# A change to a kernel

A Trainium2 kernel in raw Bass. Each change is traced through the code before it is run; then its result is given, and at the end why.

## The inputs

From the reference program:

~~~python
D_MODEL = 1024
BATCH = 1
SEQ = 512
DEPTH = 1
CTX_LEN = 256
GRID_W = 64
N_MIXERS = 3
ALPHA = (2 * DEPTH) ** 0.25
BETA = (8 * DEPTH) ** -0.25
LN_EPS = 1e-6
RMS_EPS = 1e-6
N_MOD = 6
FFN_HIDDEN = -(-8 * D_MODEL // (3 * 256)) * 256
POOL_WINDOWS = (2, 4, 8, 16)
N_POOL_GROUPS = len(POOL_WINDOWS)
POOL_GROUP_DIM = D_MODEL // N_POOL_GROUPS
HGRN_HEAD_DIM = 128
HGRN_HEADS = D_MODEL // HGRN_HEAD_DIM
HGRN_CHUNK = 64
NA_HEAD_DIM = 64
NA_HEADS = D_MODEL // NA_HEAD_DIM
NA_ROWS = 8
NA_COLS = 16
NA_QBLOCK = 16
NA_KBAND = 32
N_POOL_LAYERS = len(range(0, DEPTH, N_MIXERS))
N_HGRN_LAYERS = len(range(1, DEPTH, N_MIXERS))
N_NA_LAYERS = len(range(2, DEPTH, N_MIXERS))
DEPTH_2 = 2
N_MIXERS_2 = 2
N_MLA_LAYERS = (DEPTH_2 + 1) // N_MIXERS_2
N_HYENA_LAYERS = DEPTH_2 // N_MIXERS_2
MLA_HEADS = 8
QK_NOPE_DIM = 128
QK_ROPE_DIM = 64
V_HEAD_DIM = 128
Q_LORA_RANK = 384
KV_LORA_RANK = 256
MLA_IN_DIM = Q_LORA_RANK + KV_LORA_RANK + QK_ROPE_DIM
ROPE_THETA = 10000.0
def setup_inputs(seed=0):
    out = dict(first_inputs(seed))
    for name, value in second_inputs(seed + 1).items():
        if name != "x":
            out[name + "_2"] = value
    return out
def setup_inputs(seed=0):
    import zlib
    import numpy as np
    out = dict(_drawn_inputs(seed))
    spreads = {}
    factors = {'pool_scale': 8.0,
     'mla_g_q_2': 8.0,
     'mla_g_kv_2': 8.0,
     'hy_freq_2': 3.381,
     'ln2_g_2': 2.762,
     'hy_d_bias_2': 2.853,
     'ln2_b_2': 5.025}
    for name, (base, spread) in spreads.items():
        noise = np.random.default_rng([zlib.crc32(name.encode()), seed]).standard_normal(out[name].shape)
        drawn = base * np.exp(spread * noise) if base else spread * noise
        out[name] = __import__('jax').numpy.asarray(drawn.astype(out[name].dtype))
    for name, factor in factors.items():
        out[name] = (out[name] * factor).astype(out[name].dtype)
    return out
~~~

## The kernel

This version passes the check below. Parts that the changes do not touch are left out, as marked.

~~~python
import math
from contextlib import ExitStack
import numpy as np
import concourse.bass as bass
from concourse import mybir
F32 = mybir.dt.float32
F32R = mybir.dt.float32r
I32 = mybir.dt.int32
ACT = mybir.ActivationFunctionType
ALU = mybir.AluOpType
AX_X = mybir.AxisListType.X
P = 128
T = 512
D = 1024
KD = D // P
# ... lines 16 to 18 left out
HEADS, NOPE, ROPE, VD = 8, 128, 64, 128
RQ, RKV = 384, 256
KQ, KKV = RQ // P, RKV // P
# ... lines 22 to 55 left out
FFNS = (("up_1", "down_1", None), ("up_2", "down_2", "conv0"), ("up_3", "down_3", "conv1"))
class Signals:
    def __init__(self, new):
        self.w_landed = [new("w_landed_even"), new("w_landed_odd")]
        self.w_hi = new("w_hi")
        self.w_lo = new("w_lo")
# ... lines 62 to 64 left out
        self.x_in = new("x_in")
        self.x_tok_in = new("x_tok_in")
        self.band_in = new("band_in")
# ... lines 68 to 73 left out
        self.dve_self = new("dve_self")
# ... lines 75 to 81 stand in the diff
        self.affine = new("affine")
        self.mlp = new("mlp")
        self.sin_arg = new("sin_arg")
        self.hid = new("hid")
# ... lines 86 to 88 left out
        self.taps = new("taps")
        self.decayed = new("decayed")
        self.flt_hi = new("flt_hi")
        self.flt_lo = new("flt_lo")
# ... lines 93 to 97 left out
        self.pooled = new("pooled")
# ... lines 99 to 104 left out
        self.x_ready = new("x_ready")
        self.x_sum = new("x_sum")
        self.ln_mean = new("ln_mean")
        self.ln_centred = new("ln_centred")
        self.ln_square = new("ln_square")
        self.sq_added = new("sq_added")
        self.y_sum = new("y_sum")
        self.ln_shift = new("ln_shift")
        self.ln_turned = new("ln_turned")
# ... lines 114 to 174 left out
        self.odd_part = new("odd_part")
# ... lines 176 to 191 left out
        self.nc, self.at = nc, at
# ... lines 193 to 196 left out
class Buffers:
    def __init__(self, nc, ctx):
        self.ps = ctx.enter_context(nc.psum_tensor("ps", [P, 8, 512], F32))
        low = -(-nc.sbuf_base // 64) * 64
        sb = Place(nc, low)
        self.X = sb("x_residual", [P, KD, T])
# ... lines 203 to 205 left out
        self.WH = sb("w_hi", [P, 2, CHUNK], F32R)
        self.WL = sb("w_lo", [P, 2, CHUNK], F32R)
        self.PV = sb("params", [P, N_PARAMS])
        self.MOD = sb("mod_x", [P, 48])
        self.AFF = sb("affine", [P, 7, 2, KD])
        self.ident = sb("identity", [P, P])
        self.mean_w = sb("mean_weights", [P, P])
# ... lines 213 to 215 left out
        self.x_sum = sb("x_sum", [P, T])
        self.minus_half = sb("minus_half", [P, 4])
        norm_at = sb.at
        sb = Place(nc, norm_at)
        self.sq = sb("n_squares", [P, 4, T])
        self.sq_sum = sb("n_sum_of_squares", [P, T])
        self.val = sb("n_values", [P, KD, T])
        stage_at = sb.at
        sb = Place(nc, stage_at)
# ... lines 225 to 230 left out
        sb = Place(nc, norm_at)
        self.band = sb("pool_band", [P, 12, BAND])
# ... lines 233 to 239 stand in the diff
        self.fws = sb("fw23_bias_freq", [HY_W, 2 * HY_W + 4])
        self.fsd = sb("fw_out_sum_diff", [P, 2, 2, D])
        self.decay = sb("decay", [P, 4, T])
        self.flt = sb("filter_taps", [P, 4, T])
        odd_at = sb.at
        self.odd = sb("odd_spectrum", [P, 2, T])
        self.kspec = sb("filter_spectra", [P, 2, 4, T])
# ... lines 247 to 252 stand in the diff
        self.red = sb("sin_turns", [HY_W, T])
# ... lines 254 to 256 left out
        sb = Place(nc, norm_at)
        self.QH = sb("q_hi", [P, 6, T], F32R)
        self.QL = sb("q_lo", [P, 6, T], F32R)
        sb.at = max(sb.at, stage_at)
# ... lines 261 to 282 left out
        sb = Place(nc, heads_at)
# ... lines 284 to 286 left out
        sb = Place(nc, norm_at)
# ... lines 288 to 290 left out
        sb.at = max(sb.at, stage_at)
# ... lines 292 to 296 left out
        sb = Place(nc, y_at)
# ... lines 298 to 301 left out
        at, n = PARAMS[name]
# ... lines 303 to 305 left out
        at, n = PARAMS[name]
        return self.PV[:, at:at + n]
    def mod(self, i):
        return self.MOD[:, 8 * i:8 * i + 8]
    def norms(self):
        AFF, par_all = self.AFF, self.par_all
        return (
# ... lines 313 to 316 left out
            (EPS_2, (par_all("a_g1"), par_all("a_b1")), (ALPHA_2, AFF[:, 6, 1, :])),
# ... lines 318 to 335 stand in the diff
def unit_parts(v):
    return v // 4, v % 4 // 2, v % 2
def dft_block(kind, parity, k, f):
    return ((kind * 2 + parity) * 2 + k) * 2 + f
def down_tile(S, f, m):
    if m % 4 == 3:
# ... lines 342 to 348 stand in the diff
    def mark(self, instruction):
        instruction.then_inc(self.sem, 1)
        self.n += 1
        return self.n
def tensor_program(PE, B, S):
    ps, AH, AL = B.ps, B.AH, B.AL
    def mm3(o, lh, ll, rh, rl, start, stop, **kw):
        PE.matmul(o, lh, rh, start=start, stop=False, **kw)
        PE.matmul(o, lh, rl, start=False, stop=False, **kw)
        return PE.matmul(o, ll, rh, start=False, stop=stop, **kw)
# ... lines 359 to 367 left out
    def two_behind_norm(c, i):
        blocks = [chunk(c), chunk(c + 1)]
        behind = 3
        for k in range(KD + behind):
            for bank, at in ((0, k), (1, k - behind)):
                if 0 <= at < KD:
# ... lines 374 to 376 left out
                    ins = mm3(ps[:, bank, :], wh[:, at, :], wl[:, at, :], AH[:, at, :], AL[:, at, :],
# ... lines 378 to 405 stand in the diff
        bank = 5 if parity else 4 + 2 * f
        if group == 0:
            PE.wait_ge(S.bfly, 4 * v) if v else None
        if group == 3:
            PE.wait_ge(S.odd_copied, 2 * v + 1)
# ... lines 411 to 423 stand in the diff
            if k >= 2:
# ... lines 425 to 429 left out
            ins.then_inc(S.pooled, 1)
    def pool_linear(cc, v):
        wh, wl = chunk(cc)
        for m in range(4):
# ... lines 434 to 439 left out
            else:
                PE.wait_ge(S.x_ready, tile - 1)
# ... lines 442 to 449 left out
                ins.then_inc(S.pool_done, 1)
# ... lines 451 to 457 stand in the diff
        for k in range(KD):
            PE.wait_ge(S.ln_square, k + 1)
            square = B.sq[:, k, :] if k < 4 else B.val[:, k, :]
# ... lines 461 to 463 left out
        ins.then_inc(S.ln_turned, 1)
    def start():
        PE.wait_ge(S.hy_small_in, 48)
        PE.matmul(ps[0:HY_W, 0, :], B.fw1[:, :], B.zt[:, :], start=True, stop=True).then_inc(S.mlp, 1)
        PE.wait_ge(S.silu_c, 1)
        mod_tiles(0, 4)
        PE.wait_ge(S.consts_made, 5)
        for layer in range(2):
# ... lines 472 to 486 stand in the diff
                        PE.wait_ge(S.diff, 8)
                    elif v in (3, 4):
                        PE.wait_ge(S.x_ready, 4 * v - 8)
# ... lines 490 to 498 stand in the diff
                pool_linear(v - 2, v)
            elif v == 4:
                first_norm_mean()
# ... lines 502 to 507 stand in the diff
            ins = PE.matmul(ps[:, 7, 4 * slot + q:4 * slot + q + 1], data[:, q * P:(q + 1) * P], B.mean_w[:, 0:1],
                            start=(start and q == 0), stop=False, skip_group_check=True)
        return ins
# ... lines 511 to 515 left out
        ins.then_inc(S.ln_rstd, 1)
# ... lines 517 to 534 stand in the diff
            wh, wl = chunk(FIRST_CHUNK[name] + m)
            if m in (4, 5):
                PE.wait_ge(S.x_ready, 8 * i + m - 3)
            for k in range(KD):
                if m == 0 and i == 4:
# ... lines 540 to 547 stand in the diff
    def ffn(f, i):
        up, down, conv = FFNS[f]
        layer = f - 1
# ... lines 551 to 570 left out
        after = i + 1
        for m in range(KD):
            if m >= 2:
                PE.wait_ge(S.x_ready, 8 * after + m - 1)
            for k in range(KF):
# ... lines 576 to 578 left out
                if m == 0:
# ... lines 580 to 587 stand in the diff
                    ins.then_inc(S.w_used, 1)
                elif k == KF - 1:
                    ins.then_inc(S.down_done, 1)
    def attention():
        base = FIRST_CHUNK["mla_in"]
        def sum_squares(m):
            bank, first = (6, m == 0) if m < KQ else (7, m == KQ)
# ... lines 595 to 623 left out
        for g in range(N_GROUPS):
# ... lines 625 to 660 left out
            slot = (c + 5) % 2
# ... lines 662 to 672 left out
            def score(h, q):
                rows = slice((h % 2) * ROPE, (h % 2) * ROPE + ROPE)
# ... lines 675 to 706 left out
    def hyena():
# ... lines 708 to 714 left out
        def turn_z(half):
# ... lines 716 to 724 left out
            for q in range(4):
                for m in range(4):
                    zt_ = B.U[:, 4 * n + m, :].rearrange("p (t two) -> p two t", two=2)
                    src = zt_[:, q // 2, (q % 2) * P:(q % 2 + 1) * P]
                    ins = PE.transpose(ps[:, 4 + q, m * P:(m + 1) * P], src, B.ident[:, :])
                ins.then_inc(S.z_turned, 1)
        def forward(half, f):
            first = 4 if f == 0 else 0
# ... lines 733 to 743 left out
        def invert(half):
            PE.wait_ge(S.minus_part, 4 * half + 6 if half < 3 else 16)
            PE.wait_ge(S.plus_part, 4 * half + 6 if half < 3 else 16)
            for f in range(2):
                s = 2 * half + f
                PE.wait_ge(S.prod_lo, 4 * s + 4)
                high, low = product_slot(B, s)
# ... lines 751 to 789 left out
def product_slot(B, s):
    slot = s % 3
    return (B.YH[:, slot], B.YL[:, slot]) if slot < 2 else (B.AH[:, 0:4, :], B.AL[:, 0:4, :])
def scalar_program(SC, B, S):
    ps, X, AH = B.ps, B.X, B.AH
    def w_hi(c):
        if c >= N_CHUNKS:
            return
        if c >= 2:
            SC.wait_ge(S.w_used, c - 1)
        SC.wait_ge(S.w_landed[c % 2], 16 * (c // 2 + 1))
        SC.activation(B.WH[:, c % 2, :], B.WR[:, c % 2, :], ACT.Copy).then_inc(S.w_hi, 1)
    def start():
# ... lines 803 to 812 stand in the diff
        SC.activation(B.c_row[:, :], B.c_row[:, :], ACT.Silu).then_inc(S.silu_c, 1)
        SC.wait_ge(S.consts_made, 5)
        for layer in range(3):
            SC.wait_ge(S.sin_arg, layer + 1)
            SC.activation(B.hidn[0:HY_W, :], B.flt[0:HY_W, 0, :], ACT.Sin).then_inc(S.hid, 1)
# ... lines 818 to 826 stand in the diff
        def odd_part(v, f):
            SC.wait_ge(S.spectrum, 4 * v + (1, 4)[f])
            if v:
                SC.wait_ge(S.bfly, 4 * v)
            SC.activation(B.odd[:, f, :], ps[:, 5, :], ACT.Copy).then_inc(S.odd_copied, 1)
        def pool_parts(cc):
            for a in range(4):
                k = 4 * cc + a
                if cc == 0:
                    SC.wait_ge(S.diff, k + 1)
                    SC.activation(B.hx[:, k, :], B.hx[:, k, :], ACT.Identity,
                                  bias=B.MOD[:, k:k + 1]).then_inc(S.diff_whole, 1)
                else:
                    SC.wait_ge(S.w_used, 1)
                SC.wait_ge(S.diff_whole, k + 1)
# ... lines 842 to 859 stand in the diff
                    SC.activation(B.hx[:, k, :], B.hx[:, k, :], ACT.Identity,
                                  bias=B.MOD[:, k:k + 1]).then_inc(S.diff_whole, 1)
            elif v == 2:
# ... lines 863 to 868 left out
            elif v == 5:
                for k in range(KD):
                    SC.wait_ge(S.ln_centred, k + 1)
                    SC.activation(B.sq[:, k, :] if k < 4 else B.val[:, k, :], X[:, k, :],
                                  ACT.Square).then_inc(S.ln_square, 1)
    def square(i, k):
        if k < LEAD:
            SC.wait_ge(S.ln_centred, KD + LEAD * (i - 1) + k + 1)
# ... lines 877 to 883 stand in the diff
        if i:
            square(i, 7)
            if AFTER_NORM[i] is not None:
                w_hi(FIRST_CHUNK[AFTER_NORM[i]] + 1)
        if to_a is None:
            for k in range(KD):
                SC.wait_ge(S.ln_scaled, 8 * i + k + 1)
                SC.activation(X[:, k, :], B.val[:, k, :], ACT.Identity,
                              bias=keep[1][:, k:k + 1]).then_inc(S.ln_keep, 1)
            return
        own_gain = i == 0
        for k in range(KD + 1):
            if k < KD:
                SC.wait_ge(S.ln_scaled, 8 * i + k + 1)
                if i == 0 and k == 4:
                    SC.wait_ge(S.spectrum, 32)
                SC.activation(AH[:, k, :], B.val[:, k, :], ACT.Identity,
                              bias=to_a[1][:, k:k + 1]).then_inc(S.ln_hi, 1)
            if k and not own_gain:
                SC.activation(X[:, k - 1, :], B.val[:, k - 1, :], ACT.Identity, scale=keep[0],
                              bias=keep[1][:, k - 1:k]).then_inc(S.ln_keep, 1)
        if own_gain:
            for k in range(KD):
                SC.wait_ge(S.ln_scaled_x, k + 1)
                SC.activation(X[:, k, :], X[:, k, :], ACT.Identity,
                              bias=keep[1][:, k:k + 1]).then_inc(S.ln_keep, 1)
    def ffn(f):
        up, down, conv = FFNS[f]
        layer = f - 1
        base = FIRST_CHUNK[up]
        def first(j):
# ... lines 915 to 1027 left out
    def hyena():
# ... lines 1029 to 1055 left out
        def prod_hi(half, f):
            s = 2 * half + f
            high, _ = product_slot(B, s)
# ... lines 1059 to 1094 left out
def gpsimd_program(GP, B, S):
    own = Chain(S.pool_self)
    def w_lo(c):
        GP.wait_ge(S.w_hi, c + 1)
        GP.tensor_tensor(B.WL[:, c % 2, :], B.WR[:, c % 2, :], f32(B.WH[:, c % 2, :]),
                         ALU.subtract).then_inc(S.w_lo, 1)
# ... lines 1101 to 1106 left out
    def start():
        cleared = own.mark(GP.memset(B.fsd[:, :, :, :], 0.0))
        GP.wait_ge(S.fw_out_in, 16)
        GP.wait_ge(S.pool_self, cleared)
        for order in range(2):
            for kind, op in enumerate((ALU.add, ALU.subtract)):
                GP.tensor_tensor(B.fsd[0:HY_W, kind, order, :], B.fwo[:, order, 0], B.fwo[:, order, 1],
                                 op).then_inc(S.fw_sums, 1)
# ... lines 1115 to 1122 stand in the diff
            for a in range(4):
                k = 4 * cc + a
# ... lines 1125 to 1142 stand in the diff
        if i and AFTER_NORM[i] is not None:
            w_lo(FIRST_CHUNK[AFTER_NORM[i]] + 1)
    def ffn(f):
        up, down, _ = FFNS[f]
# ... lines 1147 to 1197 left out
def vector_program(VE, B, S):
    ps, X, AH, AL = B.ps, B.X, B.AH, B.AL
    own = Chain(S.dve_self)
    def after(t):
        VE.wait_ge(S.dve_self, t)
# ... lines 1203 to 1209 left out
    def start():
        VE.memset(B.ones[:, :], 1.0).then_inc(S.consts_made, 1)
        VE.memset(B.minus_half[:, :], -0.5).then_inc(S.consts_made, 1)
        VE.memset(B.mean_w[:, :], 1.0 / D).then_inc(S.consts_made, 1)
        VE.memset(B.lead_w[:, :], 1.0 / (LEAD * P)).then_inc(S.consts_made, 1)
        VE.memset(B.hidn[:, :], 0.0).then_inc(S.consts_made, 1)
# ... lines 1216 to 1238 stand in the diff
                own.mark(VE.tensor_tensor(B.mod(g), B.mod(g), par_all("mod_b")[:, 8 * g:8 * g + 8], ALU.add))
            after(own.n)
            if step == 0:
                VE.tensor_scalar(AFF[:, 0, 0, :], B.mod(1), 1.0, None, ALU.add).then_inc(S.affine, 1)
            elif step == 1:
                own.mark(VE.tensor_tensor(AFF[:, 0, 1, :], B.mod(2), par_all("pool_scale"), ALU.mult))
            elif step == 2:
                after(own.mark(VE.tensor_scalar(AFF[:, 1, 1, :], B.mod(4), 1.0, None, ALU.add)))
                own.mark(VE.tensor_tensor(AFF[:, 1, 0, :], par_all("ln_g0"), AFF[:, 1, 1, :], ALU.mult))
                after(own.mark(VE.tensor_tensor(AFF[:, 1, 1, :], par_all("ln_b0"), AFF[:, 1, 1, :], ALU.mult)))
# ... lines 1249 to 1256 stand in the diff
        own.mark(VE.tensor_scalar(AFF[:, 2, 0, :], par_all("ln_g0"), ALPHA_1, None, ALU.mult))
# ... lines 1258 to 1261 left out
        for layer in range(3):
            VE.wait_ge(S.mlp, layer + 1)
            arg = B.flt[0:HY_W, 0, :]
            at = 2 * HY_W
# ... lines 1266 to 1281 stand in the diff
                VE.wait_ge(S.odd_copied, 2 * v + f + 1)
                VE.wait_ge(S.spectrum, 4 * v + (2, 3)[f])
                if v >= 2:
                    VE.wait_ge(S.spec_out[kind], 32 * (v // 2))
                VE.tensor_tensor(B.kspec[:, f, 2 * kind, :], ps[:, 4 + 2 * f, :], B.odd[:, f, :],
# ... lines 1287 to 1302 stand in the diff
                    VE.wait_ge(S.pool_in, k + 1)
                    VE.scalar_tensor_tensor(out=B.hx[:, k, :], in0=ps[:, POOL_BANKS[k], :],
                                            scalar=AFF[:, 0, 0, k:k + 1], in1=B.hx[:, k, :], op0=ALU.mult,
                                            op1=ALU.subtract).then_inc(S.diff, 1)
            elif v in (2, 3):
                cc = v - 2
                for m in range(4 * cc, 4 * cc + 4):
# ... lines 1310 to 1314 left out
                    VE.scalar_tensor_tensor(out=X[:, m, :], in0=ps[:, POOL_BANKS[m], :], scalar=AFF[:, 0, 1, m:m + 1],
                                            in1=X[:, m, :], op0=ALU.mult, op1=ALU.add).then_inc(S.x_ready, 1)
# ... lines 1317 to 1323 stand in the diff
        norm(0, lambda: butterfly(7))
    def norm(i, amid=None):
        eps, to_a, keep = B.norms()[i]
        var, d2, sums = B.stat[:, 0, :], B.stat[:, 1, :], B.stat[:, 2:4, :].rearrange("p a b -> p (a b)")
        def shifted(k):
            return own.mark(VE.tensor_tensor(X[:, k, :], X[:, k, :], ps[:, 6, :], ALU.subtract))
        marks = {}
        if i:
            VE.wait_ge(S.ln_shift, i)
            marks[0] = shifted(0)
            VE.wait_ge(S.ln_turned, i + 1)
            after(own.mark(VE.tensor_copy(sums, ps[:, 7, 0:8])))
            after(own.mark(VE.tensor_tensor(d2, B.stat[:, 3, :], B.stat[:, 3, :], ALU.mult)))
            VE.scalar_tensor_tensor(out=var, in0=B.stat[:, 2, :], scalar=eps, in1=d2, op0=ALU.add,
                                    op1=ALU.subtract).then_inc(S.ln_stat, 1)
            for k in range(1, 4):
                marks[k] = shifted(k)
        VE.wait_ge(S.ln_rstd, i + 1)
        gain, bias = to_a if to_a is not None else keep
        def scaled(k, columns, dst):
            return VE.scalar_tensor_tensor(out=dst, in0=X[:, k, :], scalar=columns[:, k:k + 1], in1=ps[:, 3, :],
                                           op0=ALU.mult, op1=ALU.mult)
        def low(k):
            VE.wait_ge(S.ln_hi, 8 * i + k + 1)
            VE.scalar_tensor_tensor(out=AL[:, k, :], in0=B.val[:, k, :], scalar=bias[:, k:k + 1],
                                    in1=f32(AH[:, k, :]), op0=ALU.add, op1=ALU.subtract).then_inc(S.ln_lo, 1)
        early = 0 if i == 0 else 4
        for k in range(KD + 1):
            if amid is not None and k == 4:
                low(3)
                amid()
            if k < KD:
                if i:
                    after(marks[k])
                scaled(k, gain, B.val[:, k, :]).then_inc(S.ln_scaled, 1)
            if k < early:
                marks[k + 4] = shifted(k + 4)
                if to_a is not None:
                    low(k)
            elif k > early and to_a is not None and not (i == 0 and k == 4):
                low(k - 1)
        if i == 0:
            for k in range(KD):
                scaled(k, keep[0], X[:, k, :]).then_inc(S.ln_scaled_x, 1)
    def gather(i, done, banks, factor=None):
        def add(m):
            VE.wait_ge(*done(m))
            return VE.scalar_tensor_tensor(out=X[:, m, :], in0=ps[:, banks[m], :],
                                           scalar=1.0 if factor is None else factor[:, m:m + 1], in1=X[:, m, :],
                                           op0=ALU.mult, op1=ALU.add).then_inc(S.x_ready, 1)
# ... lines 1374 to 1380 stand in the diff
        for m in range(LEAD):
            add(m)
            if m:
                VE.wait_ge(S.x_ready, 8 * i + m + 1)
# ... lines 1385 to 1387 left out
                if m == LEAD - 1:
                    ins.then_inc(S.x_sum, 1)
# ... lines 1390 to 1392 left out
        for k in range(KD):
            ins = VE.tensor_tensor(X[:, k, :], X[:, k, :], ps[:, 6, :], ALU.subtract)
            if k < LEAD:
                ins.then_inc(S.ln_centred, 1)
# ... lines 1397 to 1399 left out
        add(5)
        for k in range(1, 6):
# ... lines 1402 to 1410 stand in the diff
        return VE.scalar_tensor_tensor(out=dst[:, 0:T - 1], in0=ps[:, bank, 1:T], scalar=B.par(name, k + 2),
                                       in1=dst[:, 0:T - 1], op0=ALU.mult, op1=ALU.add)
    def ffn(f, i):
        up, down, conv = FFNS[f]
        layer = f - 1
        base = FIRST_CHUNK[up]
        def first(j):
# ... lines 1418 to 1455 left out
        after(own.mark(VE.scalar_tensor_tensor(out=B.turns, in0=angle, scalar=-1.0, in1=angle,
                                               op0=ALU.mult, op1=ALU.max)))
# ... lines 1458 to 1537 left out
    def hyena():
# ... lines 1539 to 1569 left out
        def products(half, f):
# ... lines 1571 to 1580 left out
            _, low = product_slot(B, s)
# ... lines 1582 to 1586 left out
            for i, (part, dst) in enumerate(PRODUCT_SUMS):
                VE.wait_ge(S.prod_hi, 4 * s + i + 1)
                high, _ = product_slot(B, s)
# ... lines 1590 to 1594 left out
        def gates(half):
            order, n = divmod(half, 2)
# ... lines 1597 to 1636 left out
def sync_program(SP, B, S, a, out):
    def fetch(c):
        if c >= 2:
            SP.wait_ge(S.w_lo, c - 1)
        SP.dma_start(B.WR[:, c % 2, :], a["w_stream"][c]).then_inc(S.w_landed[c % 2], 16)
    def fetches(low, high):
# ... lines 1643 to 1652 stand in the diff
            SP.wait_ge(S.bfly, 4 * v + 2 * f + 2)
            SP.dma_start(a["spectra"][order, n, f, :, 2 * kind:2 * kind + 2, :],
                         B.kspec[:, f, 2 * kind:2 * kind + 2, :]).then_inc(S.spec_out[kind], 16)
    SP.dma_start(B.PV[:, :], a["params"]).then_inc(S.params_in, 16)
# ... lines 1657 to 1670 stand in the diff
            SP.dma_start(B.decay[:, :, :], a["decay"][1]).then_inc(S.decay_in[1], 16)
# ... lines 1672 to 1679 stand in the diff
    SP.dma_start(B.swap[:, :], a["rope_swap"]).then_inc(S.rope_in, 16)
    SP.dma_start(B.rc[:, :], a["rope_consts"]).then_inc(S.rope_in, 16)
    SP.dma_start(B.posi, a["positions"].broadcast_to([P, T])).then_inc(S.rope_in, 16)
    base_h = FIRST_CHUNK["hy_in"]
    fetches(base + 4, base_h + 6)
    SP.wait_ge(S.ln_shift, 3)
    for t, name in enumerate(("dft_fwd", "dft_inv")):
        SP.dma_start(B.raw_tabs[:, t, :], a[name].rearrange("p a b -> p (a b)")).then_inc(S.tables_in, 16)
    SP.wait_ge(S.ln_keep, 32)
# ... lines 1689 to 1713 left out
        S = Signals(lambda name: ctx.enter_context(nc.semaphore("s_" + name)))
        B = Buffers(nc, ctx)
        B.a = a
# ... lines 1717 to 1723 left out
def shape_constants():
    f32 = np.float32
    order = time_order()
# ... lines 1727 to 1729 left out
    for kind, fn in enumerate((np.cos, np.sin)):
# ... lines 1731 to 1744 left out
    decay = np.exp(-t * deltas).astype(f32)
    bands_of = []
    for tile in (0, 1, 3):
        cols = BAND_AT[tile] + np.arange(BAND)
        for win in POOL_WINDOWS:
            start = np.clip(cols - win // 2, 0, T)
            end = np.clip(cols + win - win // 2, 0, T)
            rows = tile * P + np.arange(P)[:, None]
# ... lines 1753 to 1756 left out
    rows = np.arange(P)
# ... lines 1758 to 1764 left out
def columns(v):
    return np.asarray(v).reshape(-1, P).T
# ... lines 1767 to 1771 left out
    return blocks.transpose(0, 2, 1, 3).reshape(KF, P, CHUNK)
# ... lines 1773 to 1779 stand in the diff
    parts.append(pw.transpose(0, 3, 1, 4, 2, 5).reshape(2, P, CHUNK))
# ... lines 1781 to 1809 left out
def taps(w):
    return w.reshape(3, -1, P).transpose(2, 1, 0).reshape(P, -1)
# ... lines 1812 to 1821 left out
    for layer in range(2):
# ... lines 1823 to 1854 left out
~~~

## The check

Each version is built for the chip and then run in the instruction-level simulator with its race detector on. The run must end, and the outputs must be finite and agree with the reference within bounds. A version can fail by a data race, a semaphore race, a deadlock, NaN or inf, wrong values, a read of memory that it has not written, or a refusal by the build. The simulator fills memory that was never written with NaN and refuses most reads of bytes that still belong to an earlier tile.

## Change 1, to the kernel above

~~~diff
--- before.py
+++ after.py
@@ -75,7 +75,7 @@
         self.act_self = new("act_self")
         self.pool_self = new("pool_self")
         self.silu_c = new("silu_c")
-        self.mod_in = [new(f"mod_in{i}") for i in range(MOD_RING)]
+        self.mod_in = [[new(f"mod_in{ring}_{i}") for i in range(n)] for ring, n in enumerate(MOD_SLOTS)]
         self.mod_pe = new("mod_pe")
         self.mod_dve = new("mod_dve")
         self.mod_read = new("mod_read")
@@ -233,7 +233,7 @@
         assert sb.at <= norm_at + 4 * 4 * T
         self.hx, self.hidn = self.val, self.x_sum
         sb = Place(nc, stage_at)
-        self.MW = sb("mod_ring", [P, MOD_RING, D])
+        self.MW = sb("mod_ring", [P, 3, D])
         self.c_row = sb("silu_c_row", [P, D])
         self.sc = sb("silu_c", [P, KD])
         self.fw1 = sb("fw1", [HY_EMB, HY_W])
@@ -247,6 +247,8 @@
         self.flh = sb("filter_taps_hi", [P, 4, T], F32R)
         self.fll = sb("filter_taps_lo", [P, 4, T], F32R)
         self.x_tok = sb("x_tokens", [P, 4, D])
+        own, shared = [self.MW[:, i, :] for i in range(3)], [self.x_tok[:, i, :] for i in range(4)]
+        self.mod_slots = (own[:2], own[2:] + shared, own, own + shared)
         assert sb.at <= nc.sbuf_usable_end
         sb = Place(nc, odd_at)
         self.zt = sb("positions_features", [HY_EMB, T])
@@ -318,18 +320,20 @@
             (EPS_2, None, (par_all("f_g1"), par_all("f_b1"))),
         )
 MOD_ORDER = (1, 0, 2, 3, 4, 5)
-MOD_RING = 3
-MOD_BATCHES = (10, 16, 22, 28, 34, 40, 45, 48, 48)
+MOD_PE = 12
+MOD_BATCHES = (12, 18, 24, 30, 36, 42, 46, 48, 48)
+MOD_SLOTS = (2, 5, 3, 7)
+MOD_RINGS = (0, 12, 18, 24, 48)
 MOD_READS = (16, 24, 40, 48)
 MOD_COLUMN = 16
 BAND = P + 2 * PAD
 BAND_AT = (0, P - PAD, 2 * P - PAD, T - BAND)
 BAND_KIND = (0, 1, 1, 2)
-TAP_BANKS = (0, 1, 2, 0)
+TAP_ORDER = (2, 3, 0, 1)
 LEAD = 5
 AFTER_NORM = ("up_1", "mla_in", "up_2", "hy_in", "up_3", None)
 OUT_BANKS = (0, 1, 2, 3, 0, 1, 4, 5)
-POOL_BANKS = (3, 5) * 4
+POOL_BANKS = (7, 5) * 4
 DFT_GROUPS = ((0, 1), (0, 0), (1, 0), (1, 1))
 def f32(ap):
     return ap.bitcast(F32)
@@ -342,7 +346,11 @@
         return S.w_used, FIRST_CHUNK[FFNS[f][1]] + (m + 1) * KF // 8
     return S.down_done, 6 * f + m + 1 - m // 4
 def mod_used(S, t):
-    return (S.mod_pe, t // 4 + 1) if t % 4 == 0 else (S.mod_dve, t - t // 4)
+    return (S.mod_pe, t + 1) if t < MOD_PE else (S.mod_dve, t + 1 - MOD_PE)
+def mod_place(t):
+    ring = sum(t >= first for first in MOD_RINGS[1:])
+    uses, slot = divmod(t - MOD_RINGS[ring], MOD_SLOTS[ring])
+    return ring, slot, uses
 class Chain:
     def __init__(self, sem):
         self.sem, self.n = sem, 0
@@ -378,28 +386,22 @@
                               at == 0, at == KD - 1)
                     if at == KD - 1:
                         ins.then_inc(S.w_used, 1)
-    def mod_tile(t):
-        PE.wait_ge(S.mod_in[t % MOD_RING], 16 * (t // MOD_RING + 1))
-        for n, first in enumerate(MOD_READS[:-1]):
-            if t == first:
-                PE.wait_ge(S.mod_read, n + 1)
-        at = MOD_COLUMN + t // 4
-        for k in range(KD):
-            ins = PE.matmul(ps[:, 7, at:at + 1], B.MW[:, t % MOD_RING, k * P:(k + 1) * P], B.sc[:, k:k + 1],
-                            start=(k == 0), stop=(k == KD - 1))
-        ins.then_inc(S.mod_pe, 1)
     def mod_tiles(low, high):
         for t in range(low, high):
-            if t % 4 == 0:
-                mod_tile(t)
-    def tap(v, q):
+            ring, slot, uses = mod_place(t)
+            PE.wait_ge(S.mod_in[ring][slot], 16 * (uses + 1))
+            at = MOD_COLUMN + t
+            for k in range(KD):
+                ins = PE.matmul(ps[:, 7, at:at + 1], B.mod_slots[ring][slot][:, k * P:(k + 1) * P], B.sc[:, k:k + 1],
+                                start=(k == 0), stop=(k == KD - 1))
+            ins.then_inc(S.mod_pe, 1)
+    def taps(v):
         n, order, kind = unit_parts(v)
-        if q == 3:
-            PE.wait_ge(S.decayed, 4 * v + 1)
-        elif v:
-            PE.wait_ge(S.decayed, 4 * v - (0, 2, 1)[q])
-        PE.matmul(ps[:, TAP_BANKS[q], :], B.hidn[:, q * P:(q + 1) * P], B.fsd[:, kind, order, n * 512:(n + 1) * 512],
-                  start=True, stop=True).then_inc(S.taps, 1)
+        for at, q in enumerate(TAP_ORDER):
+            if v:
+                PE.wait_ge(S.decayed, 4 * v - 3 + at)
+            PE.matmul(ps[:, q, :], B.hidn[:, q * P:(q + 1) * P], B.fsd[:, kind, order, n * 512:(n + 1) * 512],
+                      start=True, stop=True).then_inc(S.taps, 1)
     def transform(v, group):
         f, parity = DFT_GROUPS[group]
         kind = v % 2
@@ -411,13 +413,14 @@
         for k in range(2):
             b = dft_block(kind, parity, k, f)
             q = 2 * parity + k
-            PE.wait_ge(S.flt_lo, 4 * v + q + 1)
+            PE.wait_ge(S.flt_lo, 4 * v + TAP_ORDER.index(q) + 1)
             ins = mm3(ps[:, bank, :], B.tabh[:, b, :], B.tabl[:, b, :], B.flh[:, q, :], B.fll[:, q, :],
                       k == 0, k == 1)
         ins.then_inc(S.spectrum, 1)
     def pool_windows():
         PE.wait_ge(S.x_tok_in, 16)
         PE.wait_ge(S.band_in, 16)
+        PE.wait_ge(S.mod_read, 1)
         for k in range(KD):
             if k == 1:
                 PE.wait_ge(S.odd_copied, 4)
@@ -451,7 +454,7 @@
     def first_norm_mean():
         for k in range(KD):
             PE.wait_ge(S.x_ready, k + 1)
-            ins = PE.matmul(ps[:, 3, :], B.mean_w[:, :], B.X[:, k, :], start=(k == 0), stop=(k == KD - 1))
+            ins = PE.matmul(ps[:, 7, :], B.mean_w[:, :], B.X[:, k, :], start=(k == 0), stop=(k == KD - 1))
         ins.then_inc(S.ln_mean, 1)
     def first_norm_squares(v):
         PE.wait_ge(S.odd_copied, 2 * v + 2)
@@ -472,15 +475,13 @@
             PE.wait_ge(S.hid, layer + 1)
             PE.matmul(ps[0:HY_W, 0, :], B.fws[:, layer * HY_W:(layer + 1) * HY_W], B.hidn[0:HY_W, :],
                       start=True, stop=True).then_inc(S.mlp, 1)
-            mod_tiles(4 + 3 * layer, 7 + 3 * layer)
+            mod_tiles(4 + 4 * layer, 8 + 4 * layer)
         PE.wait_ge(S.hid, 3)
         PE.wait_ge(S.fw_sums, 4)
-        for q in range(4):
-            tap(0, q)
+        taps(0)
         for v in range(8):
             if v < 7:
-                for q in range(3):
-                    tap(v + 1, q)
+                taps(v + 1)
             for group in range(4):
                 if group == 0:
                     if v == 2:
@@ -490,9 +491,6 @@
                     elif v == 6:
                         PE.wait_ge(S.ln_stat, 1)
                 transform(v, group)
-            if v < 7:
-                tap(v + 1, 3)
-                mod_tiles(MOD_BATCHES[v], MOD_BATCHES[v + 1])
             if v == 1:
                 pool_windows()
             elif v in (2, 3):
@@ -502,6 +500,7 @@
             elif v == 5:
                 first_norm_squares(v)
             elif v == 6:
+                PE.wait_ge(S.decayed, 32)
                 inverse_rows_of(0, 3)
     def columns(slot, data, start):
         for q in range(4):
@@ -517,18 +516,12 @@
     def leading_mean(i):
         PE.wait_ge(S.x_sum, i)
         PE.matmul(ps[:, 6, :], B.lead_w[:, :], B.x_sum[:, :], start=True, stop=True).then_inc(S.ln_mean, 1)
-    def shift_but_last(i):
+    def norm(i):
         PE.wait_ge(S.y_sum, i)
-        PE.matmul(ps[:, 6, :], B.mean_w[:, :], B.x_sum[:, :], start=True, stop=False)
-    def norm(i):
+        PE.matmul(ps[:, 6, :], B.mean_w[:, :], B.x_sum[:, :], start=True, stop=True).then_inc(S.ln_shift, 1)
         columns(1, B.x_sum, True)
-        PE.wait_ge(S.sq_added, 6 * i)
-        columns(0, B.sq_sum, False)
-        PE.wait_ge(S.x_ready, 8 * i + 8)
-        PE.matmul(ps[:, 6, :], B.mean_w[:, :], B.X[:, 7, :], start=False, stop=True).then_inc(S.ln_shift, 1)
-        columns(1, B.X[:, 7, :], False)
-        PE.wait_ge(S.ln_square, 8 * i + 8)
-        columns(0, B.sq[:, 3, :], False).then_inc(S.ln_turned, 1)
+        PE.wait_ge(S.sq_added, 7 * i)
+        columns(0, B.sq_sum, False).then_inc(S.ln_turned, 1)
         inverse_rows_of(i, 3)
     def out_linear(name, i, rh, rl):
         for m in range(KD):
@@ -540,8 +533,6 @@
                     PE.wait_ge(S.out_lo, k + 1)
                 if (m, k) == (LEAD, 4):
                     leading_mean(i)
-                if (m, k) == (7, 7):
-                    shift_but_last(i)
                 ins = mm3(ps[:, OUT_BANKS[m], :], wh[:, k, :], wl[:, k, :], rh[:, k, :], rl[:, k, :],
                           k == 0, k == KD - 1)
             ins.then_inc(S.w_used, 1)
@@ -580,8 +571,6 @@
                     PE.wait_ge(S.hidden_lo, KF * f + k + 1)
                 if (m, k) == (LEAD, 4):
                     leading_mean(after)
-                if (m, k) == (7, 16):
-                    shift_but_last(after)
                 ins = mm3(ps[:, 4 + m % 2, :], wh[:, block % 8, :], wl[:, block % 8, :], B.HH[:, k, :],
                           B.HL[:, k, :], k == 0, k == KF - 1)
                 if block % 8 == 7:
@@ -803,10 +792,6 @@
         SC.dma_start(B.fwo, B.a["hy_fw_out"]).then_inc(S.fw_out_in, 16)
         SC.dma_start(B.tabr, B.a["dft_fwd"]).then_inc(S.dft_in, 16)
         SC.dma_start(B.decay[:, :, :], B.a["decay"][0]).then_inc(S.decay_in[0], 16)
-        SC.dma_start(B.x_tok[:, :, :], B.a["x_tokens"]).then_inc(S.x_tok_in, 16)
-        SC.dma_start(B.band[:, :, :], B.a["pool_band"]).then_inc(S.band_in, 16)
-        for k in range(KD):
-            SC.dma_start(X[:, k, :], B.a["xT"][k * P:(k + 1) * P, :]).then_inc(S.x_in, 16)
         SC.wait_ge(S.params_in, 16)
         SC.activation(B.sc[:, :], B.par_all("c"), ACT.Silu).then_inc(S.silu_c, 1)
         SC.wait_ge(S.row_in, 16)
@@ -818,9 +803,15 @@
             if layer == 0:
                 SC.wait_ge(S.dft_in, 16)
                 SC.activation(B.tabh[:, :, :], B.tabr, ACT.Copy).then_inc(S.dft_hi, 1)
+            elif layer == 1:
+                for k in range(KD):
+                    SC.dma_start(X[:, k, :], B.a["xT"][k * P:(k + 1) * P, :]).then_inc(S.x_in, 16)
+                SC.dma_start(B.band[:, :, :], B.a["pool_band"]).then_inc(S.band_in, 16)
+        w_hi(0)
+        w_hi(1)
         def filter_hi(v):
-            for q in range(4):
-                SC.wait_ge(S.decayed, 4 * v + q + 1)
+            for at, q in enumerate(TAP_ORDER):
+                SC.wait_ge(S.decayed, 4 * v + at + 1)
                 if v:
                     SC.wait_ge(S.spectrum, 4 * v - (1 if q < 2 else 0))
                 SC.activation(B.flh[:, q, :], B.flt[:, q, :], ACT.Copy).then_inc(S.flt_hi, 1)
@@ -842,18 +833,16 @@
                 SC.activation(AH[:, a, :], B.hx[:, k, :], ACT.Copy).then_inc(S.diff_hi, 1)
         for v in range(8):
             filter_hi(v)
-            odd_part(v, 0)
-            odd_part(v, 1)
-            if v == 0:
-                w_hi(0)
-                w_hi(1)
+            if v == 1:
                 SC.wait_ge(S.x_in, 16 * KD)
                 SC.wait_ge(S.affine, 1)
                 SC.wait_ge(S.fw_sums, 4)
                 for k in range(KD):
                     SC.activation(B.hx[:, k, :], X[:, k, :], ACT.Identity, bias=B.MOD[:, k:k + 1],
                                   scale=B.AFF[:, 0, 0, k:k + 1]).then_inc(S.pool_in, 1)
-            elif v == 1:
+            odd_part(v, 0)
+            odd_part(v, 1)
+            if v == 1:
                 pool_parts(0)
                 for k in range(4, KD):
                     SC.wait_ge(S.diff, k + 1)
@@ -877,7 +866,7 @@
         else:
             SC.wait_ge(S.x_ready, 8 * i + k + 1)
         if k >= 4:
-            SC.wait_ge(S.sq_added, 6 * (i - 1) + max(k - 4, 1))
+            SC.wait_ge(S.sq_added, 7 * (i - 1) + max(k - 4, 1))
         SC.activation(B.sq[:, k % 4, :], X[:, k, :], ACT.Square).then_inc(S.ln_square, 1)
     def norm(i):
         eps, to_a, keep = B.norms()[i]
@@ -1115,8 +1104,8 @@
         GP.wait_ge(S.dft_hi, 1)
         GP.tensor_tensor(B.tabl[:, :, :], B.tabr, f32(B.tabh[:, :, :]), ALU.subtract).then_inc(S.dft_lo, 1)
         def filter_lo(v):
-            for q in range(4):
-                GP.wait_ge(S.flt_hi, 4 * v + q + 1)
+            for at, q in enumerate(TAP_ORDER):
+                GP.wait_ge(S.flt_hi, 4 * v + at + 1)
                 GP.tensor_tensor(B.fll[:, q, :], B.flt[:, q, :], f32(B.flh[:, q, :]),
                                  ALU.subtract).then_inc(S.flt_lo, 1)
         def pool_lo(cc):
@@ -1125,18 +1114,17 @@
                 GP.wait_ge(S.diff_hi, k + 1)
                 GP.tensor_tensor(B.AL[:, a, :], B.hx[:, k, :], f32(B.AH[:, a, :]),
                                  ALU.subtract).then_inc(S.diff_lo, 1)
+        w_lo(0)
+        w_lo(1)
         for v in range(8):
-            if v == 6:
-                norm(0)
             filter_lo(v)
-            if v == 0:
-                w_lo(0)
-                w_lo(1)
-            elif v in (1, 2):
+            if v in (1, 2):
                 pool_lo(v - 1)
             elif v == 4:
                 w_lo(2)
                 w_lo(3)
+            elif v == 6:
+                norm(0)
     def norm(i):
         GP.wait_ge(S.ln_stat, i + 1)
         power(0).then_inc(S.ln_power, 1)
@@ -1216,23 +1204,19 @@
         AFF, par_all = B.AFF, B.par_all
         def mod_tile(t):
             m = 8 * MOD_ORDER[t // 8] + t % 8
-            src = B.MW[:, t % MOD_RING, :]
-            VE.wait_ge(S.mod_in[t % MOD_RING], 16 * (t // MOD_RING + 1))
+            ring, slot, uses = mod_place(t)
+            src = B.mod_slots[ring][slot]
+            VE.wait_ge(S.mod_in[ring][slot], 16 * (uses + 1))
             VE.tensor_tensor_reduce(out=src, in0=src, in1=B.c_row[:, :], scale=1.0, scalar=0.0, op0=ALU.mult,
                                     op1=ALU.add, accum_out=B.MOD[:, m:m + 1]).then_inc(S.mod_dve, 1)
+        def mod_columns():
+            VE.wait_ge(S.mod_pe, MOD_PE)
+            own.mark(VE.tensor_copy(B.mod(1), ps[:, 7, MOD_COLUMN:MOD_COLUMN + 8]))
+            VE.tensor_copy(B.MOD[:, 0:4], ps[:, 7, MOD_COLUMN + 8:MOD_COLUMN + 12]).then_inc(S.mod_read, 1)
+            VE.wait_ge(S.mod_read, 1)
         def mod_read(step):
             low, high = ((0,) + MOD_READS)[step], MOD_READS[step]
-            VE.wait_ge(S.mod_pe, high // 4)
-            VE.wait_ge(S.mod_dve, high - high // 4)
-            for a in range(low // 8, high // 8):
-                group = B.mod(MOD_ORDER[a])
-                at = MOD_COLUMN + 2 * a
-                ins = VE.tensor_copy(group.rearrange("p (h k) -> p h k", h=2)[:, :, 0], ps[:, 7, at:at + 2])
-                if a == high // 8 - 1:
-                    ins.then_inc(S.mod_read, 1)
-                else:
-                    own.mark(ins)
-            VE.wait_ge(S.mod_read, step + 1)
+            VE.wait_ge(S.mod_dve, high - MOD_PE)
             after(own.n)
             for a in range(low // 8, high // 8):
                 g = MOD_ORDER[a]
@@ -1249,8 +1233,7 @@
                 own.mark(VE.tensor_tensor(AFF[:, 1, 1, :], AFF[:, 1, 1, :], B.mod(3), ALU.add))
         def mod_tiles(low, high):
             for t in range(low, high):
-                if t % 4:
-                    mod_tile(t)
+                mod_tile(t)
                 if t + 1 in MOD_READS:
                     mod_read(MOD_READS.index(t + 1))
         VE.wait_ge(S.params_in, 16)
@@ -1266,16 +1249,16 @@
             after(own.mark(VE.tensor_scalar(arg, ps[0:HY_W, 0, :], B.fws[:, at + layer:at + layer + 1],
                                             B.fws[:, at + 3:at + 4], ALU.add, ALU.mult)))
             reduced(arg, B.red[:, :]).then_inc(S.sin_arg, 1)
-            VE.wait_ge(S.silu_c, 2)
-            mod_tiles((0, 4, 7)[layer], (4, 7, 10)[layer])
-        def decayed(v, q):
+        VE.wait_ge(S.silu_c, 2)
+        def decays(v):
             VE.wait_ge(S.decay_in[v // 4], 16)
-            VE.wait_ge(S.taps, 4 * v + q + 1)
-            if v:
-                VE.wait_ge(S.flt_lo, 4 * v - 3 + q)
-            else:
-                VE.wait_ge(S.hid, 3)
-            VE.tensor_tensor(B.flt[:, q, :], ps[:, TAP_BANKS[q], :], B.decay[:, q, :], ALU.mult).then_inc(S.decayed, 1)
+            for at, q in enumerate(TAP_ORDER):
+                VE.wait_ge(S.taps, 4 * v + at + 1)
+                if v:
+                    VE.wait_ge(S.flt_lo, 4 * v - 3 + at)
+                else:
+                    VE.wait_ge(S.hid, 3)
+                VE.tensor_tensor(B.flt[:, q, :], ps[:, q, :], B.decay[:, q, :], ALU.mult).then_inc(S.decayed, 1)
         def butterfly(v):
             kind = v % 2
             for f in range(2):
@@ -1287,16 +1270,15 @@
                                  ALU.add).then_inc(S.bfly, 1)
                 VE.tensor_tensor(B.kspec[:, f, 2 * kind + 1, :], ps[:, 4 + 2 * f, :], B.odd[:, f, :],
                                  ALU.subtract).then_inc(S.bfly, 1)
-        for q in range(4):
-            decayed(0, q)
+        decays(0)
+        mod_columns()
         for v in range(7):
             low, high = MOD_BATCHES[v], MOD_BATCHES[v + 1]
-            for q in range(3):
-                decayed(v + 1, q)
-            mod_tiles(low, low + 2)
+            middle = min(low + 3, high)
+            mod_tiles(low, middle)
+            decays(v + 1)
+            mod_tiles(middle, high)
             butterfly(v)
-            decayed(v + 1, 3)
-            mod_tiles(low + 2, high)
             if v == 1:
                 for k in range(KD):
                     VE.wait_ge(S.pooled, k + 1)
@@ -1317,7 +1299,7 @@
             elif v == 4:
                 VE.wait_ge(S.ln_mean, 1)
                 for k in range(KD):
-                    VE.tensor_tensor(X[:, k, :], X[:, k, :], ps[:, 3, :], ALU.subtract).then_inc(S.ln_centred, 1)
+                    VE.tensor_tensor(X[:, k, :], X[:, k, :], ps[:, 7, :], ALU.subtract).then_inc(S.ln_centred, 1)
             elif v == 5:
                 VE.wait_ge(S.ln_turned, 1)
                 VE.tensor_scalar(B.stat[:, 0, :], ps[:, 5, 0:4], EPS_1, None, ALU.add).then_inc(S.ln_stat, 1)
@@ -1374,7 +1356,7 @@
         def add_square(k):
             VE.wait_ge(S.ln_square, 8 * i + k + 1)
             if k > 1:
-                VE.wait_ge(S.sq_added, 6 * (i - 1) + k - 1)
+                VE.wait_ge(S.sq_added, 7 * (i - 1) + k - 1)
             VE.tensor_tensor(B.sq_sum[:, :], B.sq[:, 0, :] if k == 1 else B.sq_sum[:, :], B.sq[:, k % 4, :],
                              ALU.add).then_inc(S.sq_added, 1)
         VE.wait_ge(S.ln_keep, 8 * i)
@@ -1402,9 +1384,13 @@
             add_square(k)
         add(6)
         VE.wait_ge(S.x_ready, 8 * i + 7)
-        VE.tensor_tensor(B.x_sum[:, :], X[:, 5, :], X[:, 6, :], ALU.add).then_inc(S.y_sum, 1)
+        partial = own.mark(VE.tensor_tensor(B.x_sum[:, :], X[:, 5, :], X[:, 6, :], ALU.add))
         add_square(6)
         add(7)
+        VE.wait_ge(S.x_ready, 8 * i + 8)
+        after(partial)
+        VE.tensor_tensor(B.x_sum[:, :], B.x_sum[:, :], X[:, 7, :], ALU.add).then_inc(S.y_sum, 1)
+        add_square(7)
     def conv_taps(dst, bank, name, k):
         after(own.mark(VE.scalar_tensor_tensor(out=dst[:, 1:T], in0=ps[:, bank, 0:T - 1], scalar=B.par(name, k),
                                                in1=dst[:, 1:T], op0=ALU.mult, op1=ALU.add)))
@@ -1643,10 +1629,17 @@
         for c in range(low, high):
             fetch(c)
     def modulation(low, high):
-        for t in range(low, high):
-            if t >= MOD_RING:
-                SP.wait_ge(*mod_used(S, t - MOD_RING))
-            SP.dma_start(B.MW[:, t % MOD_RING, :], a["mod_t"][t]).then_inc(S.mod_in[t % MOD_RING], 16)
+        for t in range(low, min(high, 48)):
+            ring, slot, uses = mod_place(t)
+            if uses:
+                SP.wait_ge(*mod_used(S, t - MOD_SLOTS[ring]))
+            elif ring == 2:
+                SP.wait_ge(*mod_used(S, (10, 11, 17)[slot]))
+            elif ring == 3 and slot < 3:
+                SP.wait_ge(*mod_used(S, 21 + slot))
+            elif ring == 3:
+                SP.wait_ge(S.pooled, 8)
+            SP.dma_start(B.mod_slots[ring][slot], a["mod_t"][t]).then_inc(S.mod_in[ring][slot], 16)
     def spectrum_out(v):
         n, order, kind = unit_parts(v)
         for f in range(2):
@@ -1657,14 +1650,17 @@
     for dst, name in ((B.zt, "hy_z"), (B.fw1, "hy_fw1"), (B.fws, "hy_small")):
         SP.dma_start(dst[:, :], a[name]).then_inc(S.hy_small_in, 16)
     SP.dma_start(B.c_row[:, :], a["c_row"].broadcast_to([P, D])).then_inc(S.row_in, 16)
-    modulation(0, MOD_RING)
+    modulation(0, 2)
     SP.dma_start(B.ident[:, :], a["identity"]).then_inc(S.ident_in, 16)
-    modulation(MOD_RING, MOD_BATCHES[0] + 2)
+    modulation(2, 20)
     SP.wait_ge(S.dft_lo, 1)
     fetch(0)
     fetch(1)
     for v in range(8):
-        modulation(min(MOD_BATCHES[v] + 2, MOD_BATCHES[v + 1]), min(MOD_BATCHES[v] + 4, MOD_BATCHES[v + 1]))
+        if v == 0:
+            SP.wait_ge(*mod_used(S, 16))
+            SP.dma_start(B.x_tok[:, :, :], a["x_tokens"]).then_inc(S.x_tok_in, 16)
+        modulation(*((20, 21), (21, 26), (26, 34), (34, 40), (40, 46), (46, 48), (48, 48), (48, 48))[v])
         spectrum_out(v)
         if v == 2:
             SP.wait_ge(S.decayed, 16)
@@ -1672,8 +1668,6 @@
         if v == 4:
             fetch(2)
             fetch(3)
-        if v < 7:
-            modulation(min(MOD_BATCHES[v] + 4, MOD_BATCHES[v + 1]), min(MOD_BATCHES[v + 1] + 2, 48))
     base = FIRST_CHUNK["mla_in"]
     fetches(4, base + 4)
     SP.wait_ge(S.ln_shift, 1)
@@ -1773,7 +1767,7 @@
 def modulation_stream(w):
     by_tile, rows = by_output_tile(w), np.ascontiguousarray(w.T).reshape(48, P, D)
     tiles = [8 * MOD_ORDER[t // 8] + t % 8 for t in range(48)]
-    return np.stack([by_tile[m] if t % 4 == 0 else rows[m] for t, m in enumerate(tiles)])
+    return np.stack([by_tile[m] if t < MOD_PE else rows[m] for t, m in enumerate(tiles)])
 def weight_stream(i):
     parts = []
     pw = i["pool_w"][0].reshape(2, 2, 2, P, 2, P)
~~~

### Trace

1. Hunks in order.
- `mod_in` becomes 17 semaphores. `mod_slots` puts rings over `MW` (3 slots) and `x_tok` (4 slots).
- Constants: `MOD_PE`=12, rings start at 0, 12, 18, 24; `TAP_ORDER`; taps use banks 0-3; `POOL_BANKS` becomes 7/5.
- PE: `mod_tiles`, `taps`, new waits `mod_read` 1 and `decayed` 32; first mean moves to bank 7; `shift_but_last` is removed.
- ACT: x and band loads, `w_hi(0/1)` and `pool_in` move; filter order; `sq_added` stride is 7.
- Pool: `w_lo(0/1)` earlier, `norm(0)` after `filter_lo(6)`.
- DVE: `mod_columns`, `decays`, `add_square(7)`, `x_sum` takes X[7].
- SP: ring loads and the `x_tok` load. Host stream uses `t < MOD_PE`.

2. Slots. Lengths of `mod_slots` are 2, 5, 3, 7, equal to `MOD_SLOTS`. t=0..11 alternate MW0/MW1. t=12 is MW2, 13..16 are x_tok 0..3, 17 is MW2 again. t=18,19,20 are MW0,1,2 and 21..23 repeat. t=24..26 are MW0..2, 27..30 are x_tok, 31 is MW0.

3. Does each load wait for the last reader? t=2 waits `mod_pe` 1. t=17 waits `mod_used(12)`, `mod_dve` 1. t=18/19 wait tiles 10/11, the last of MW0/MW1. t=20 waits tile 17. t=24..26 wait `21 + slot`, the last owners. t=27..30 wait `pooled` 8, so pool reads of `x_tok` are complete. t=31 waits tile 24, and t=47 waits tile 40. The token load waits `mod_used(16)`, `mod_dve` 5, which covers tiles 12..16. No overwrite. The early fill of `x_tok` has no older owner either: the kernel's start loaded it there with no wait.

4. Semaphore values: use u of a slot waits `16 * (uses + 1)`, and its next DMA is issued only after the consumer. The Trainium skill asks for one semaphore per in-flight slot; that holds. 14 more semaphores against the 256 on the core, of which some are reserved: `Signals` covers about 135 lines, mostly one each, so there is likely room.

5. Start-up cycle? SP's `modulation(2, 20)` stops at t=17 until DVE has done tile 12. That needs `decays(0)` (`taps`, `hid` 3) and `mod_columns` (`mod_pe` 12). PE does tiles 0-3, 4-7, 8-11 before `hid` 3, with loads freed by `mod_pe`. ACT does its three layers before `w_hi(0)`, so `hid` 3 comes without weights. `fw_sums` comes before Pool's `w_lo(0)`. Then t=17..19 load, `dft_lo` is met, `fetch(0)`, `fetch(1)` issue, and ACT and Pool go on. No cycle.

6. Modulation values. Tiles 0..7 map to m=8..15, copied from columns 16..23 into `mod(1)`; 8..11 map to m=0..3 from columns 24..27. Tiles 12..15 accumulate into MOD 4..7. `modulation_stream` has the same split. Each single-column group ends before the next `start`, which clears bits and not data. `mod_read(0)` waits `mod_dve` 4 and `after(own.n)`; the second copy was waited by `mod_read` 1. Step 1 waits 12 and step 3 waits 36; these match tiles 12..23 and 12..47.

7. Bank 7: can a pool window overwrite modulation columns before the copy? `pool_windows` now waits `mod_read` 1, incremented by the copy from the last columns; the copy to `mod(1)` precedes it on DVE's strict FIFO. The affine/`pool_in` path also orders both before the diffs. First mean: could it overwrite bank 7 while DVE still reads output 6? Its own k=0 wait is only `x_ready` 1, but `transform(4, 0)` has waited `4 * v - 8` = 8. That closes it. DVE then reads bank 7 after `ln_mean`.

8. Tap banks. `taps(v)` waits `decayed` 4v-3+at, the same position of the previous unit: v=1 gives 1..4, v=7 gives 25..28. `decays(v)` waits `flt_lo` 4v-3+at, and that follows `flt_hi`, so both readers of `flt[q]` are done. `filter_hi` waits `spectrum` 4v for q=2,3 (last used by group 3) and 4v-1 for q=0,1 (group 2). `transform` waits index+1: q=2,3 at 1,2 and q=0,1 at 3,4. Consistent.

9. Bank 3 is shared by tap q=3 and `inverse_rows_of(0, 3)`. At v=6 PE issues `taps(7)`, transforms, then waits `decayed` 32. DVE supplies it from `decays(7)` after tiles 46, 47. SP loads those at its v=5, waiting tiles 39, 40, done in DVE's v=4. `decays(7)` needs `filter_lo(6)`, which now stands before Pool's `norm(0)`. Pool then waits `ln_stat` 1, given at DVE v=5. No cycle.

10. Middle trips. DVE v=1: tiles 18,19,20, `decays(2)`, 21,22,23, `butterfly(1)`. SP v=0 loaded 20 (tile 17 done in DVE v=0) and v=1 loads 21..25, with 24 and 25 needing tiles 21 and 22. v=2: 24..29; SP's 27..30 wait `pooled` 8, which needs DVE's v=1 diffs only. Its 33 waits tile 26, before `decays(3)`. v=3: 34 and 35 wait 27 and 28. v=4: SP's 45 waits tile 38, before `decays(5)`. `spec_out` thresholds come from earlier trips. `decayed` 16 before the decay reload covers units 0..3.

11. ACT v=1 now does `pool_in` before `odd_part(1)`. It needs `affine`, given at tile 15 in DVE v=0; tile 15 is loaded without waiting for ACT past its start-up layers. PE's `odd_copied` waits follow later. x loads are issued at layer 1, and `x_in` is waited in full. Butterfly(0) does not need `pool_in`. Closed.

12. Later norms. `add_square` counts k=1..7, so 7 per norm. Squares 4,5,6,7 reuse sq 0..3 and wait 1,1,2,3 within the norm, each the add that reads that slot (sq 0 and 1 by add 1). ACT's `square(i,7)` waits `x_ready` 8i+8, from `add(7)` ahead of DVE's wait on `ln_square` 8i+8. No deadlock.

13. `x_sum` first takes X5+X6 with an own mark, then waits `x_ready` 8i+8 and `after(partial)` before adding X7. The first five tiles had their own mean removed, so mean_w on X5+X6+X7 gives the remaining mean. PE waits `y_sum` i and writes bank 6 with start and stop true; DVE's bank 6 subtractions precede that increment. In bank 7, `columns(1, ..., True)` clears the bits, and `columns(0, ..., False)` overwrites clear columns. `ln_shift` still increments once. The removed `x_ready` and `ln_square` waits are implied by `y_sum` and `sq_added` 7i.

14. Operands: slot views are `[P, D]` SBUF, legal for PE weights, DVE and DMA; Pool gets no PSUM operand. MW stays 3 slots, so space is unchanged. Lines 434-439 and 1310-1314 are left out; nothing printed conflicts with them.

15. No fault follows from the printed lines. The riskiest access is modulation tiles sharing `x_tok`, closed by `SP.wait_ge(*mod_used(S, 16))` and `SP.wait_ge(S.pooled, 8)`; next is bank 3, closed by `PE.wait_ge(S.decayed, 32)`. The forecast is a pass.

Verdict before the run: it passes the check (chance of passing: 84 in 100).

### Result

The version passed the check. It also gave the right result on a Trainium2 chip.

## Why change 1 passed

A near version failed with a data race:

~~~text
PsumBankConflict: PSUM bank conflict (core 0): DVE READ(ps) and the earlier PE WRITE(ps) both use PSUM bank 3, partitions 0-31, and nothing orders them: the earlier instruction is PE instruction #333 and engine DVE is only synchronized with PE instructions through #331.
Prior Instruction I-1311 :  PE Matmult wait:S[s_decayed]>=22 out=[dt.float32@ps_set+1536:[[4096, 128], [1, 512]]] in=[dt.float32@fw_out_sum_diff_79_set+1536:[[4096, 128], [1, 512]], dt.float32@x_sum_63_set+384:[[512, 128], [1, 128]]] start_tensor_calc=True stop_tensor_calc=True tile_size=(128, 128) tile_position=(0, 0)  update:S[s_taps]++1
[cut]
~~~

From that version to this one:

~~~diff
--- before.py
+++ after.py
@@ -1300,5 +1300,5 @@
                 VE.wait_ge(S.ln_mean, 1)
                 for k in range(KD):
-                    VE.tensor_tensor(X[:, k, :], X[:, k, :], ps[:, 3, :], ALU.subtract).then_inc(S.ln_centred, 1)
+                    VE.tensor_tensor(X[:, k, :], X[:, k, :], ps[:, 7, :], ALU.subtract).then_inc(S.ln_centred, 1)
             elif v == 5:
                 VE.wait_ge(S.ln_turned, 1)
~~~

The easiest break is where the first mean sits. `TAP_ORDER` and `ps[:, q, :]` now give tap q=3 bank 3, which the old `TAP_BANKS = (0, 1, 2, 0)` left to the mean. So the change moves the mean out of bank 3 on both sides: `first_norm_mean` writes `ps[:, 7, :]`, and DVE's centring at v=4 must then subtract `ps[:, 7, :]`.

The near version differs only in that read, still `ps[:, 3, :]`. The message's PE write waits `s_decayed` >= 22. By `4 * v - 3 + at` that is v=6, at=1, q=3, issued in PE's v=5 trip. DVE counts 22 in `decays(5)`, before its v=4 centring, so nothing orders the tap against a centring read. The message does not print the DVE instruction; the centring is likely, as the only differing line.

The rule is from the message: two engines on one bank and partitions need an order. The Trainium skill's PSUM page says the same for the chip, per bank and quadrant.

Bank 7 is safe on both sides. Before the mean, `transform(4, 0)` waits `x_ready` 8, so DVE has read the last pool output. After it, taps and transforms use banks 0 to 6, PE's modulation columns ended at tile 11, and the next printed bank 7 write is `columns(1, B.x_sum, True)` behind `y_sum`.

The trace in hindsight. The forecast was right. Step 7 decided most of it: it moved the mean to bank 7 and closed the overwrite of output 6 by `4 * v - 8` = 8. It ended at "DVE then reads bank 7 after ln_mean" and did not ask which PE write could hit the bank during that read. Step 8 gave the tap counts but did not tie q=3 in bank 3 to the mean's move, and step 15 ranked `x_tok` and `inverse_rows_of` as the riskiest instead. Step 4's room for semaphores was an estimate over left-out lines, which the build settles; step 14 left two omitted ranges open. The pass settles the start-up and ring order in the simulator, and the chip run gave the right result.

To carry over. When tap or scratch banks are reassigned in a software-pipelined kernel, check that the writer and every reader of the displaced value moved together, and that the next trip's early PE writes cannot reach the bank still being read.
